# A change to a kernel

A Trainium2 kernel in raw Bass. Each change is traced through the code before it is run; then its result is given, and at the end why.

## The inputs

From the reference program:

~~~python
D_MODEL = 1024
BATCH = 1
SEQ = 512
DEPTH = 1
DEC_BATCH = 8
DEC_SEQ = 16
PAST_LEN = 1024
CHUNK = 64
CONV_W = 4
LRU_WIDTH = 1024
LRU_HEADS = 8
LRU_BLOCK = LRU_WIDTH // LRU_HEADS
LRU_C = 8.0
D_INNER = 2 * D_MODEL
SSD_HEAD_DIM = 64
SSD_HEADS = D_INNER // SSD_HEAD_DIM
SSD_GROUPS = 4
HEADS_PER_GROUP = SSD_HEADS // SSD_GROUPS
D_STATE = 128
SSD_CONV_DIM = D_INNER + 2 * SSD_GROUPS * D_STATE
N_BRANCH = 2
FFN_DIM = 2816
EPS = 1e-6
IN_COLS = 2 * LRU_WIDTH + D_INNER + SSD_CONV_DIM + SSD_HEADS + N_BRANCH * D_MODEL
kernel_name = 'hybrid_rglru_ssd_macaron_stream_step'
~~~

The reference program's inputs, by name, type and shape:

~~~text
x_prompt: float32 [1, 512, 1024]
x_sample: float32 [8, 16, 1024]
state_lru_conv: float32 [1, 8, 3, 1024]
state_lru_h: float32 [1, 8, 1024]
state_ssd_conv: float32 [1, 8, 3, 3072]
state_ssd_h: float32 [1, 8, 32, 64, 128]
norm_ffn1_g: float32 [1, 1024]
ffn1_w_up: float32 [1, 1024, 5632]
ffn1_w_down: float32 [1, 2816, 1024]
norm_mix_g: float32 [1, 1024]
w_in: float32 [1, 1024, 9248]
b_gate: float32 [1, 2048]
lru_conv_w: float32 [1, 4, 1024]
lru_conv_b: float32 [1, 1024]
lru_w_rg: float32 [1, 8, 128, 128]
lru_b_rg: float32 [1, 1024]
lru_w_ig: float32 [1, 8, 128, 128]
lru_b_ig: float32 [1, 1024]
lru_lambda: float32 [1, 1024]
ssd_conv_w: float32 [1, 4, 3072]
ssd_conv_b: float32 [1, 3072]
ssd_dt_bias: float32 [1, 32]
ssd_A_log: float32 [1, 32]
ssd_D: float32 [1, 32]
ssd_norm_g: float32 [1, 2048]
w_br_lru: float32 [1, 1024, 1024]
w_br_ssd: float32 [1, 2048, 1024]
w_out: float32 [1, 1024, 1024]
norm_ffn2_g: float32 [1, 1024]
ffn2_w_up: float32 [1, 1024, 5632]
ffn2_w_down: float32 [1, 2816, 1024]
norm_final_g: float32 [1024]
~~~

## The kernel

This version passes the check below. Parts that the changes do not touch are left out, as marked.

~~~python
from contextlib import ExitStack
import concourse.bass as bass
from concourse import mybir
F32 = mybir.dt.float32
F32R = mybir.dt.float32r
ACT = mybir.ActivationFunctionType
ALU = mybir.AluOpType
P = 128
D_MODEL = 1024
SEQ, DEC_B, DEC_L = 512, 8, 16
TOK = SEQ + DEC_B * DEC_L
HALF = TOK // 2
KT = D_MODEL // P
NT = TOK // P
FFN = 2816
FFN_GROUPS = [8, 8, 6]
HEADS, HD, NS = 32, 64, 128
GROUPS, HPG = 4, 8
# ... lines 19 to 22 left out
HIST = 3
BLOCKS, BLOCK = TOK // DEC_L, HIST + DEC_L
LAST = SEQ // DEC_L - 1
TAIL = HIST * (1 + DEC_B)
# ... lines 27 to 33 stand in the diff
U_DT, O_DT = U_FFN1 + FFN_UNITS, O_FFN1 + FFN_UNITS
U_GL, O_GL = U_DT + 1, O_DT + 1
U_LRU, O_LRU = U_GL + 1, O_GL + 1
# ... lines 37 to 51 left out
GATE_AFTER = 2
# ... lines 53 to 59 left out
        before, beside, behind, beside_last, middle, late = FILL[g]
# ... lines 61 to 75 left out
U_AT, O_AT = {("gl", 0): U_GL}, {("gl", 0): O_GL}
U_OUT, O_OUT = U_GRP, O_GRP
for name, units, outs in mixer_order():
    U_AT[name], O_AT[name] = U_OUT, O_OUT
    U_OUT, O_OUT = U_OUT + units, O_OUT + outs
U_FFN2, O_FFN2 = U_OUT + KT, O_OUT + KT
U_END, O_FIN = U_FFN2 + FFN_UNITS, O_FFN2 + FFN_UNITS
TAIL_OUTS = 2
STACK = 4
TAIL_DMAS = 4 * STACK + 2
NORM_AT = 2
GBUF_AT = {name: n for n, name in enumerate(
# ... lines 88 to 90 left out
V_LCW, V_BR, V_BI, V_LAM, V_NF1, V_NMIX, V_NF2, V_SNG, V_BG = (128 + x for x in (0, 32, 40, 48, 56, 64, 72, 80, 96))
V_NFIN = 128 + 112
V_SET1, V_END = 120, 248
SQG = PAIRS + 1
SQ_X, SQ_MIX, SQ_GRP, SQ_FFN2, SQ_FIN = 0, NT, NT + KT, NT + KT + GROUPS * SQG, NT + 2 * KT + GROUPS * SQG
# ... lines 96 to 110 left out
N_PARAMS, N_CONST = 25, 17
SEMAPHORES = """const x_half xin0 xin1 xin2 xin3 xin4 params w_in0 w_in1 w_hi_done w_lo_done out_ready out_free
sq_clear sq_done sq_part sq_added sq_summed ln_ready rs_act rs_step xn_done xh_done xl_done raw_v ff_th ff_s ff_hi ff_lo start_v start_a g1_in w_part0 w_part1 w_part2 w_part_hi w_part_lo g1_mm g1_cp hist_mm vec_mm
# ... lines 114 to 119 stand in the diff
def stacked(rows, c):
    return rows.rearrange("r (j c n) -> c r j n", c=STACK, n=P)[c]
def halves(ap):
    return ap.rearrange("p (h c) -> p h c", h=2)
def sampled(ap):
    return ap.rearrange("p (b c) -> p b c", b=DEC_B)
def layer(nc, x_prompt, x_sample, state_lru_conv, state_lru_h, state_ssd_conv, state_ssd_h,
# ... lines 127 to 133 left out
    with ctx:
        def sb(stack, name, shape, dt=F32):
            return stack.enter_context(nc.sbuf_tensor(name, shape, dt))
# ... lines 137 to 142 left out
        resid = sb(ctx, "resid", [P, KT, TOK])
        with ExitStack() as lru:
            yl_hi = sb(lru, "yl_hi", [P, KT, TOK], F32R)
        with ExitStack() as over:
            acc_ssd = sb(over, "acc_ssd", [P, KT, TOK])
# ... lines 148 to 153 stand in the diff
        w_hi = sb(ctx, "w_hi", [P, 2, KT, P], F32R)
        w_lo = sb(ctx, "w_lo", [P, 2, KT, P], F32R)
        ident = sb(ctx, "ident", [P, P])
        ones = sb(ctx, "ones", [P, P])
        le_mask = sb(ctx, "le_mask", [P, 2, P])
# ... lines 159 to 168 left out
        h_tail = sb(ctx, "h_tail", [P, 1 + DEC_B, KT])
        head_row = sb(ctx, "head_row", [P, 3, HEADS])
        eps_col = sb(ctx, "eps_col", [P, 1])
# ... lines 172 to 177 stand in the diff
        g1 = sb(ctx, "g1", [P, KT])
        with ExitStack() as sc:
            x_rows = sb(sc, "x_rows", [P, NT, D_MODEL])
        act_hi = sb(ctx, "act_hi", [P, KT, TOK], F32R)
        act_lo = sb(ctx, "act_lo", [P, KT, TOK], F32R)
        with ExitStack() as sc:
# ... lines 184 to 188 left out
            ff_t = sb(sc, "ff_t", [P, TOK])
            ff_a = sb(sc, "ff_a", [P, TOK])
            ff_g = sb(sc, "ff_g", [P, TOK])
            ff_h = sb(sc, "ff_h", [P, TOK])
            with ExitStack() as first:
                hist_rows = sb(first, "hist_rows", [STACK * DEC_B * HIST, CONV_TILES // STACK, P])
# ... lines 195 to 200 stand in the diff
        mix = ExitStack()
        ext = sb(mix, "ext", [P, BLOCKS, BLOCK])
# ... lines 203 to 220 left out
        with ExitStack() as sc:
# ... lines 222 to 234 left out
            after = sb(sc, "after", [P, HPG, P])
# ... lines 236 to 241 left out
        pu = [ctx.enter_context(nc.psum_tensor(f"pu{i}", [P, 2, 512], F32)) for i in range(2)]
        pn = [ctx.enter_context(nc.psum_tensor(f"pn{i}", [P, 2, 512], F32)) for i in range(2)]
# ... lines 244 to 252 left out
        def v(col, n=1):
            return vec[:, bass.ds(col, n)]
# ... lines 255 to 261 left out
        h_src = state_ssd_h[0].rearrange("b (q two) p n -> q (two p) b n", two=2)
        h_dst = ssd_h_s[0].rearrange("b (q two) p n -> q (two p) b n", two=2)
# ... lines 264 to 271 stand in the diff
            def load(k, base, per, i, src, nk=KT, wide=False):
                side = (base + k) % 2
                if not (isinstance(i, int) and base + per * i + k < 2):
                    sp.wait_ge(s["w_lo_done"], per * i + (base + k - 1))
                dst = w_raw[:, side, 0:nk, :]
                if wide:
                    dst = w_raw[:, side, :, :].rearrange("p (k two) c -> p k (two c)", two=2)
                sp.dma_start(dst, src).then_inc(s[f"w_in{side}"], 16)
            def cols(w, c, k0=0, nk=KT, width=P):
# ... lines 281 to 290 stand in the diff
                    tile0 += n
            for t in range(NT):
                src = x_prompt[0, t * P:(t + 1) * P, :] if t < NT - 1 else x_sample.rearrange("b l d -> (b l) d")
                sp.dma_start(x_rows[:, t, :], src).then_inc(s[f"xin{t}"], 16)
            for c in range(4):
                sp.dma_start(w_raw[:, 0, 2 * c:2 * c + 2, :], cols(ffn1_w_up[0], 0, 2 * c, 2)).then_inc(
# ... lines 297 to 350 left out
        def _(pool):
# ... lines 352 to 491 left out
            def load_merge(m):
                last = GBUF_AT["gl", KT - 1] if m == KT - 2 else max(n for name, n in GBUF_AT.items() if name[1] == m)
# ... lines 494 to 506 left out
            for c in range(STACK):
                last, rest = slice(c * TAIL, c * TAIL + HIST), slice(c * TAIL + HIST, (c + 1) * TAIL)
# ... lines 509 to 517 left out
        def _(pe):
# ... lines 519 to 534 left out
            def unit(ub, ob, per_u, per_o, i, hi, lo, nk=KT, ready=None, amid=None):
                pe.wait_ge(s["w_lo_done"], i * per_u + (ub + 1))
                open_out(i * per_o + ob)
                products(out(ob), ub % 2, [(t, t) for t in range(nk)], hi, lo, ready, amid)
# ... lines 539 to 541 left out
                    ins = pe.matmul(pn[0][:, h, 0:HALF], ones[:, :], rvar[:, h * HALF:(h + 1) * HALF],
                                    start=True, stop=True)
                ins.then_inc(s["sq_summed"], 1)
# ... lines 545 to 560 stand in the diff
                    with pe.Fori(0, KT // 2 - (1 if last else 0)) as i:
                        for k in range(2):
                            unit(ud + k, od + k, 2, 2, i, mid_hi, mid_lo, n, ready=hidden if k == 0 else None)
# ... lines 564 to 569 stand in the diff
                    ins = pe.matmul(fin_sums[:, t:t + 1], rvar[:, t * P:(t + 1) * P], ones[:, 0:1], start=True, stop=True)
                ins.then_inc(s["fin_sum"], 1)
            def last_unit(u, o, hi, lo, nk):
                pe.wait_ge(s["w_lo_done"], u + 1)
# ... lines 574 to 585 left out
            def first_unit():
                open_out(O_FFN1)
                dst = out(O_FFN1)
# ... lines 589 to 598 left out
            def first_rows():
                pe.wait_ge(s["params"], 16 * N_PARAMS)
                pe.wait_ge(s["g1_cp"], 1)
                n = STACK * DEC_B * HIST
                for j in range(CONV_TILES // STACK):
                    ins = pe.transpose(pn[1][:, j // 4, (j % 4) * n:(j % 4 + 1) * n],
                                       hist_rows[:, j, :], ident[0:n, 0:n])
                ins.then_inc(s["hist_mm"], 1)
                pe.wait_ge(s["rs_act"], 1)
                pe.wait_ge(s["rs_step"], 1)
                pe.transpose(pn[0][:, 0, 0:P], vec_rows[:, 0, :], ident[:, :]).then_inc(s["gates_mm"], 1)
                pe.transpose(pn[0][:, 0, P:P + V_SET1], vec_rows[0:V_SET1, 1, :], ident[0:V_SET1, 0:V_SET1])
                n = DEC_B * KT
                pe.transpose(pn[0][:, 1, 0:n], h0_rows[:, :], ident[0:n, 0:n]).then_inc(s["vec_mm"], 1)
# ... lines 613 to 848 left out
        def _(act):
            def cut_weights(u, per, i):
                side = u % 2
                act.wait_ge(s[f"w_in{side}"], i * (8 * per) + 16 * (u // 2 + 1))
                act.activation(w_hi[:, side, :, :], w_raw[:, side, :, :], ACT.Copy).then_inc(s["w_hi_done"], 1)
# ... lines 854 to 856 left out
            def square_tile(sq, side, src, dst=None):
                if not (isinstance(sq, int) and sq < 2):
                    act.wait_ge(s["sq_added"], sq - 1)
                act.activation(dst or squares[:, side, 0:src.shape[1]], src, ACT.Square).then_inc(s["sq_done"], 1)
            def norm_rstd(n, scale, tmp=rtmp[:, :], between=None):
# ... lines 862 to 869 left out
                act.activation(rstd[:, :], tmp, ACT.Exp, scale=-0.5).then_inc(s["rs_act"], 1)
            def norm_cut(k):
                act.wait_ge(s["xn_done"], XN_MIX + k + 1)
# ... lines 873 to 879 stand in the diff
                        act.activation(ff_t[:, :], ff_g[:, :], ACT.Tanh, scale=0.5).then_inc(s["ff_th"], 1)
# ... lines 881 to 907 stand in the diff
                        act.wait_ge(s["out_free"], od + k + 1)
                        square_tile(SQ_FIN + k, 0, resid[:, k, :])
                        act.activation(x_gain[:, k, :], resid[:, k, :], ACT.Copy, scale=v(V_NFIN + k)).then_inc(s["fin_g"], 1)
                        act.wait_ge(s["sq_added"], SQ_FIN + KT - 2)
                        for h in range(2):
                            part = slice(h * HALF, (h + 1) * HALF)
# ... lines 914 to 916 left out
                                token_root(0)
                                act.wait_ge(s["out_free"], O_FIN)
# ... lines 919 to 924 stand in the diff
                act.activation(fin[:, 2, cols], fin[:, 1, cols], ACT.Sqrt).then_inc(s["fin_a"], 1)
            act.dma_start(g1_rows[:, :], norm_ffn1_g[0].rearrange("(k p) -> k p", p=P)).then_inc(s["g1_in"], 16)
            def cut_part(c):
                act.wait_ge(s[f"w_part{c}" if c < 3 else "w_in0"], 16)
                act.activation(w_hi[:, 0, 2 * c:2 * c + 2, :], w_raw[:, 0, 2 * c:2 * c + 2, :], ACT.Copy).then_inc(
# ... lines 930 to 948 left out
            def lru_decay():
                lam = vec[:, V_LAM:V_LAM + KT]
                act.wait_ge(s["start_v"], 1)
                act.activation(lam_t[:, 0, :], lam, ACT.Abs).then_inc(s["start_a"], 1)
                act.wait_ge(s["start_a"], 1)
                act.activation(lam_t[:, 1, :], lam_t[:, 0, :], ACT.Exp, scale=-1.0).then_inc(s["start_a"], 1)
                act.wait_ge(s["start_v"], 2)
                act.activation(lam_t[:, 3, :], lam_t[:, 2, :], ACT.Ln).then_inc(s["start_a"], 1)
# ... lines 957 to 966 left out
            def to_ext(o, n, dst, w, bias):
                pair = pu[o % 2][:, :, 0:HALF].rearrange("p h (b c) -> p h b c", c=DEC_L)
# ... lines 969 to 1239 left out
            with act.Fori(0, KT // 2) as i:
                for k in range(2):
# ... lines 1242 to 1244 left out
                    act.activation(feature_tile(x_hi, i * 2 + k), feature_tile(resid, i * 2 + k), ACT.Copy,
                                   scale=v(i * 2 + (V_NF2 + k))).then_inc(s["xh_done"], 1)
            ffn(U_FFN2, O_FFN2, 22, 2 + GROUPS, act_hi, True)
            def rows_out(t, banks):
                act.wait_ge(s["out_ready"], O_FIN + t + 1)
                act.wait_ge(s["fin_v"], 5 if t < 2 else 10)
                act.activation(y_out[:, t, 0:banks * 512].rearrange("p (b c) -> p b c", b=banks), fin_at[t][:, 0:banks, :], ACT.Copy,
                               scale=fin[:, 5, t:t + 1]).then_inc(s["y_a"], 1)
# ... lines 1253 to 1258 left out
        def _(dve):
            def stt(dst, a, scalar, b, op0, op1):
                return dve.scalar_tensor_tensor(out=dst, in0=a, scalar=scalar, in1=b, op0=op0, op1=op1)
            def cut_weights(u, per, i):
                side = u % 2
                dve.wait_ge(s["w_hi_done"], i * per + (u + 1))
                dve.tensor_tensor(w_lo[:, side, :, :], w_raw[:, side, :, :], w_hi[:, side, :, :].bitcast(F32),
                                  ALU.subtract).then_inc(s["w_lo_done"], 1)
# ... lines 1267 to 1277 left out
            def norm_scale(n, scale, t=rtmp[:, :], between=None, amid=None):
                var, r = rvar[:, :], rstd[:, :]
                def step(j, ins):
# ... lines 1281 to 1292 left out
            def norm_tile(k):
# ... lines 1294 to 1296 left out
                stt(squares[:, k % 2, :], resid[:, k, :], v(V_NMIX + k), rstd[:, :], ALU.mult, ALU.mult).then_inc(s["xn_done"], 1)
            def norm_rest(k):
                dve.wait_ge(s["xh_done"], XH_MIX + (k + 1))
                dve.tensor_tensor(act_lo[:, k, :], squares[:, k % 2, :], act_hi[:, k, :].bitcast(F32),
                                  ALU.subtract).then_inc(s["xl_done"], 1)
            def scale_raw(o):
                dve.wait_ge(s["out_ready"], o + 1)
                dve.tensor_tensor(out(o), out(o), halves(rstd[:, :]), ALU.mult).then_inc(s["raw_v"], 1)
# ... lines 1305 to 1312 stand in the diff
                            cut_weights(uu + 2, 2, i)
                        dve.wait_ge(s["ff_th"], i + (cc + 1))
# ... lines 1315 to 1333 stand in the diff
                        r = halves(feature_tile(resid, i * 2 + k))
                        stt(r, out(od + k), 0.25, r, ALU.mult, ALU.add).then_inc(s["out_free"], 1)
                        if gi == len(FFN_GROUPS) - 1:
                            add_square(i * 2 + ((SQ_FIN if final else SQ_MIX) + k), k)
                            if not final:
# ... lines 1339 to 1349 stand in the diff
                            part = slice(h * HALF, (h + 1) * HALF)
                            r = resid[:, KT - 1, part]
                            if h == 0:
                                dve.wait_ge(s["fin_half"], 1)
                                stt(r, out(O_FIN - 1)[:, h, :], 0.25, r, ALU.mult, ALU.add).then_inc(s["fin_r"], 1)
                            else:
                                token_scale(0)
                                dve.wait_ge(s["out_ready"], O_FIN)
                                stt(r, out(O_FIN - 1)[:, h, :], 0.25, r, ALU.mult, ALU.add).then_inc(s["out_free"], 1)
# ... lines 1359 to 1364 stand in the diff
                chained("fin_v", 5 * part, dve.tensor_scalar(fin[:, 1, cols], fin_sums[:, cols], 1.0 / D_MODEL, EPS, ALU.mult, ALU.add), 1)
            def token_scale(part):
                f = [fin[:, k, (slice(0, 2), slice(2, NT))[part]] for k in range(6)]
                dve.wait_ge(s["fin_a"], part + 1)
# ... lines 1369 to 1372 left out
            def chained(name, base, ins, j):
                ins.then_inc(s[name], 1)
                dve.wait_ge(s[name], base + j)
            def lru_decay():
# ... lines 1377 to 1386 left out
                chained("start_v", 0, dve.tensor_tensor(lt[7], lt[7], lt[6], ALU.add), 8)
                chained("start_v", 0, dve.tensor_scalar(lru_c[:, :], lt[7], -4.0, None, ALU.mult), 9)
# ... lines 1389 to 1397 stand in the diff
                for two in range(2):
                    half = slice(two * HD, (two + 1) * HD)
                    dve.tensor_copy(d_skip[half, :], d_row[half, two::2])
                dve.wait_ge(s["vec_mm"], 1)
                dve.tensor_copy(h0_lru[:, :, :].rearrange("p k b -> p b k"), pn[0][:, 1, 0:KT * DEC_B].rearrange("p (b k) -> p b k", b=DEC_B))
                chained("start_v", 0, dve.tensor_copy(vec[:, :], pn[0][:, 0, 0:V_END]), 1)
# ... lines 1404 to 1416 left out
            for k in range(KT):
                if k % 2 == 0:
                    c = k // 2
                    dve.wait_ge(s["w_part_hi"] if c < 3 else s["w_hi_done"], c + 1 if c < 3 else 1)
                    part = slice(2 * c, 2 * c + 2)
# ... lines 1422 to 1431 left out
            dve.tensor_tensor(halves(dt_raw[:, :]), out(O_DT)[0:HEADS], halves(rstd[0:HEADS, :]), ALU.mult).then_inc(s["out_free"], 1)
# ... lines 1433 to 1438 left out
            dve.tensor_scalar(gl_buf[0], gl_buf[0], 1.0, None, ALU.add).then_inc(s["out_free"], 1)
# ... lines 1440 to 1554 left out
                    dve.tensor_scalar(gl_buf[m], gl_buf[m], 1.0, None, ALU.add).then_inc(s["out_free"], 1)
# ... lines 1556 to 1604 left out
                    dve.tensor_tensor(halves(acc), halves(rstd[:, :]), out(o), ALU.mult).then_inc(s["out_free"], 1)
# ... lines 1606 to 1610 left out
                    dve.tensor_tensor(halves(br_t), halves(rstd[:, :]), out(o), ALU.mult).then_inc(s["out_free"], 1)
# ... lines 1612 to 1615 left out
                    dve.tensor_tensor(halves(acc), halves(acc), out(o), ALU.add).then_inc(s["out_free"], 1)
# ... lines 1617 to 1830 left out
                        halves(feature_tile(x_res, i * 2 + k)), ALU.mult, ALU.add).then_inc(s["out_free"], 1)
# ... lines 1832 to 1868 left out
~~~

## The check

Each version is built for the chip and then run in the instruction-level simulator with its race detector on. The run must end, and the outputs must be finite and agree with the reference within bounds. A version can fail by a data race, a semaphore race, a deadlock, NaN or inf, wrong values, a read of memory that it has not written, or a refusal by the build. The simulator fills memory that was never written with NaN and refuses most reads of bytes that still belong to an earlier tile.

## Change 1, to the kernel above

~~~diff
--- before.py
+++ after.py
@@ -27,7 +27,18 @@
 EPS = 1e-6
 TINY = 1e-30
 GELU_C, GELU_A = 0.7978845608028654, 0.044715
-UP_UNITS = [2 * n for n in FFN_GROUPS]
+PLAIN = [8, 0, 0]
+UP_UNITS = [2 * n for n in PLAIN]
+RUNS = tuple((f, gi) for f in range(2) for gi in range(len(FFN_GROUPS)) if not PLAIN[gi])
+RUN_AT = {run: sum(FFN_GROUPS[gi] for _, gi in RUNS[:n]) for n, run in enumerate(RUNS)}
+KH = KT // 2
+Q_PER, C_PER, SUM_PER, CUT_PER, U_PER = 7, 4, 3, 5, 2
+Q1, Q5, Q6, Q2, Q7, Q3, Q4 = range(1, 8)
+C_G1, C_S3, C_S2, C_UP1 = range(1, 5)
+SUM_A, SUM_S2, SUM_S4 = range(1, 4)
+CUT_S2, CUT_W1, CUT_S31, CUT_S4, CUT_W22 = range(1, 6)
+U_UP2, U_GATE2 = 1, 2
+TN_AT = 2
 FFN_UNITS = sum(UP_UNITS) + 8 * len(FFN_GROUPS)
 PRE_OUTS = NT
 U_FFN1, O_FFN1 = 0, PRE_OUTS
@@ -114,6 +125,7 @@
 hist_in ext_in conv tail_in wg_in gates_mm lru_v lru_a htail_in spill e_out es_in0 es_in1 yl_hi_done yl_lo_done
 dt_v dt_a dt_p after_v da_in0 da_in1 xb_th xb_out z_th ssd_p ssd_a ssd_v bseq
 h0_in0 h0_in1 hs_step old_mm old_cp c_split fs_mm fs_cp ns_mm ns_v hs_out0 hs_out1 hp_mm hp_cp hp_out yz yn_hi_done yn_lo_done br_s gl_th gl_mul gl_out0 gl_out1 gl_in gl_next gl_last gs_add gs_out
+tn_x tn_t tn_v tn_hi tn_lo bn_v bn_hi bn_lo st_in0 st_in1 st_sum st_hi st_lo st_q st_c st_u
 ma_in0 ma_in1 ma_in2 ma_in3 mg_b mg_v mh_done ml_done reload tail_mm tail_cp tails_out fin_half fin_r fin_sq fin_add fin_g fin_sum fin_a fin_v y_a y_v y_dma""".split()
 def feature_tile(buf, i):
     return buf[:, bass.ds(i, 1), :].rearrange("p o n -> p (o n)")
@@ -148,6 +160,8 @@
             es = sb(over, "es", [P, 2, PAIRS, P])
             h0_a = sb(over, "h0_a", [P, 2, DEC_B, NS])
             h0_b = sb(over, "h0_b", [P, 2, DEC_B, NS])
+        with ExitStack() as over:
+            xq = sb(over, "xq", [P, 2, KT, TOK])
         x_hi = sb(ctx, "x_hi", [P, KT, TOK], F32R)
         x_lo = sb(ctx, "x_lo", [P, KT, TOK], F32R)
         w_raw = sb(ctx, "w_raw", [P, 2, KT, P])
@@ -172,6 +186,8 @@
         ln_col = sb(ctx, "ln_col", [P, 1])
         squares = sb(ctx, "squares", [P, 2, TOK])
         rstd = sb(ctx, "rstd", [P, TOK])
+        with ExitStack() as over:
+            s_raw = sb(over, "s_raw", [P, 2, TOK])
         rtmp = sb(ctx, "rtmp", [P, TOK])
         rvar = sb(ctx, "rvar", [P, TOK])
         xss = sb(ctx, "xss", [P, NT])
@@ -195,6 +211,13 @@
                 h0_rows = sb(first, "h0_rows", [DEC_B * KT, P])
                 vec_rows = sb(first, "vec_rows", [P, 2, P])
                 g1_rows = sb(first, "g1_rows", [KT, P])
+            with ExitStack() as seven:
+                s_hi = sb(seven, "s_hi", [P, 3, KH, P], F32R)
+                t_hi = sb(seven, "t_hi", [P, 4, KH, HALF], F32R)
+                with ExitStack() as over:
+                    t_raw = sb(over, "t_raw", [P, 4, KH, HALF])
+                t_lo = sb(seven, "t_lo", [P, 4, KH, HALF], F32R)
+                s_lo = sb(seven, "s_lo", [P, 3, KH, P], F32R)
             y_out = sb(sc, "y_out", [P, NT, D_MODEL])
             fin = sb(sc, "fin", [P, 8, NT])
             x_gain = sb(sc, "x_gain", [P, KT, TOK])
@@ -264,8 +287,25 @@
         hp_dst = ssd_h_p[0, 0].rearrange("(q two) p n -> (two p) q n", two=2)
         def ffn_plan(u, o, ci):
             for gi, n in enumerate(FFN_GROUPS):
-                yield gi, n, u, o, ci, u + 2 * n, o + 2 * n
-                u, o, ci = u + 2 * n + KT, o + 2 * n + KT, ci + n
+                ups = UP_UNITS[gi]
+                yield gi, n, u, o, ci, u + ups, o + ups
+                u, o, ci = u + ups + KT, o + ups + KT, ci + n
+        def run_of(u, gi):
+            return RUN_AT.get((int(u != U_FFN1), gi))
+        def raw_blocks(m):
+            w1, w2 = ((w_raw[:, a, :, :].rearrange("p (s k) c -> p s k c", s=2) for a in range(2)) if m % 2 == 0 else
+                      (xq[:, a, 0:KH, HALF:HALF + 2 * P].rearrange("p k (s c) -> p s k c", s=2) for a in range(2)))
+            both = w_raw[:, :, 0:KH, :] if m % 2 == 0 else xq[:, :, 0:KH, HALF:HALF + P]
+            return w1, w2, both
+        def banks(m):
+            o = O_FFN2 if m >= RUN_AT[1, 1] else O_FFN1
+            return (pu[o % 2], pu[(o + 1) % 2]) if m % 2 == 0 else (pn[0], pn[1])
+        def side(m, other=0):
+            return ((U_FFN2 if m >= RUN_AT[1, 1] else U_FFN1) + other) % 2
+        def sums(i):
+            return s_raw[:, i, 0:KH * P].rearrange("p (k c) -> p k c", k=KH)
+        def more_sums(i):
+            return squares[:, i, 0:KH * P].rearrange("p (k c) -> p k c", k=KH)
         block = ctx.enter_context(nc.Block())
         @block.sync
         def _(sp):
@@ -281,10 +321,27 @@
                 return w[k0 * P:(k0 + nk) * P, bass.ds(c, width)].rearrange("(k p) c -> p k c", p=P)
             def load_ffn(u, o, ci, w_up, w_down, first):
                 tile0 = 0
-                for gi, n, uu, _, _, ud, _ in ffn_plan(u, o, ci):
-                    with sp.Fori(1 if first and gi == 0 else 0, n) as i:
-                        for k in range(2):
-                            load(k, uu, 2, i, cols(w_up, i * P + (tile0 * P + k * FFN)))
+                for gi, n, uu, oo, _, ud, _ in ffn_plan(u, o, ci):
+                    run = run_of(u, gi)
+                    if run is None:
+                        with sp.Fori(1 if first and gi == 0 else 0, n) as i:
+                            for k in range(2):
+                                load(k, uu, 2, i, cols(w_up, i * P + (tile0 * P + k * FFN)))
+                        read = oo + 2 * n
+                    else:
+                        for i in range(n):
+                            m = run + i
+                            if i == 0:
+                                sp.wait_ge(s["w_lo_done"], uu)
+                            elif i == 1 and gi == 1:
+                                sp.wait_ge(s["out_ready"], read)
+                            else:
+                                sp.wait_ge(s["st_lo"], CUT_PER * (m - 2) + CUT_W22)
+                            w1, w2, _ = raw_blocks(m)
+                            gate, up = (tile0 + i) * P, FFN + (tile0 + i) * P
+                            for dst, c, k0 in ((w2[:, 1], up, 0), (w1[:, 0], gate, 0), (w2[:, 0], up, KH), (w1[:, 1], gate, KH)):
+                                sp.dma_start(dst, cols(w_up, c, k0, KH)).then_inc(s[f"st_in{m % 2}"], 16)
+                        sp.wait_ge(s["st_lo"], CUT_PER * (run + n - 2) + CUT_W22)
                     with sp.Fori(0, KT // 2) as i:
                         for k in range(2):
                             load(k, ud, 2, i, cols(w_down, i * (2 * P) + k * P, tile0, n), n)
@@ -545,16 +602,22 @@
             def ffn(u, o, ci, x_hi, x_lo, mid_hi, mid_lo, xh0, between, after):
                 cut = ("xh_done", "xl_done", xh0, 0)
                 for gi, n, uu, ou, cc, ud, od in ffn_plan(u, o, ci):
+                    run = run_of(u, gi)
+                    if run is not None:
+                        if gi == 1:
+                            fill_flags(int(u != U_FFN1))
+                        for i in range(n):
+                            pair(run + i, cc + i, i, ou)
+                        pe.wait_ge(s["ff_s"], 2 * (cc + n - 1))
                     if gi == 0:
                         if u == U_FFN1:
                             first_unit()
                         else:
                             unit(uu, ou, 2, 2, 0, x_hi, x_lo, ready=cut, amid={5: between})
                         unit(uu + 1, ou + 1, 2, 2, 0, x_hi, x_lo)
-                    with pe.Fori(1 if gi == 0 else 0, n) as i:
-                        for k in range(2):
-                            unit(uu + k, ou + k, 2, 2, i, x_hi, x_lo)
-                    if gi == 0:
+                        with pe.Fori(1, n) as i:
+                            for k in range(2):
+                                unit(uu + k, ou + k, 2, 2, i, x_hi, x_lo)
                         after()
                     hidden = ("ff_hi", "ff_lo", cc, n - 2)
                     last = u == U_FFN2 and gi == len(FFN_GROUPS) - 1
@@ -564,6 +627,55 @@
                     if last:
                         unit(ud + KT - 2, od + KT - 2, 0, 0, 0, mid_hi, mid_lo, n)
                         last_unit(ud + KT - 1, od + KT - 1, mid_hi, mid_lo, n)
+            def fill_flags(f):
+                pe.wait_ge(s["tn_lo"], KH * (f + 1))
+                pe.wait_ge(s["bn_lo"], KH * (f + 1))
+                if f == 0:
+                    pe.wait_ge(s["start_v"], 1)
+                else:
+                    pe.wait_ge(s["tail_cp"], TAIL_OUTS)
+                    pe.wait_ge(s["rs_step"], 4 * (GROUPS + 2) + 4)
+                for bank in (pn[1][:, 0, 0:HALF], pn[0][:, 0, 0:HALF]):
+                    pe.matmul(bank, w_hi[:, side(RUN_AT[f, 1], 1), 0, :], x_hi[:, KH, 0:HALF], start=True, stop=True)
+            def seventh(dst, hi, lo, b_hi, b_lo, start, stop):
+                for k in range(KH):
+                    for w, a in ((hi, b_hi), (lo, b_hi), (hi, b_lo)):
+                        ins = pe.matmul(dst, w(k), a(k), start=start and k == 0 and w is hi and a is b_hi,
+                                        stop=stop and k == KH - 1 and a is b_lo, skip_group_check=True)
+                ins.then_inc(s["st_q"], 1)
+            def pair(m, tile, i, ob):
+                two, one = banks(m)
+                up1, x, g1_, g2 = two[:, 0, 0:HALF], two[:, 1, 0:HALF], one[:, 0, 0:HALF], one[:, 1, 0:HALF]
+                def wt(buf, side, k0):
+                    return lambda k: buf[:, side, k0 + k, :]
+                def xt(buf, k0, h):
+                    return lambda k: buf[:, k0 + k, h * HALF:(h + 1) * HALF]
+                def tt(buf, j):
+                    return lambda k: buf[:, j, k, :]
+                def q(dst, w, a, start=False, stop=False):
+                    seventh(dst, wt(w_hi if w[0] == "w" else s_hi, *w[1:]), wt(w_lo if w[0] == "w" else s_lo, *w[1:]),
+                            xt(x_hi, *a[1:]) if a[0] == "x" else tt(t_hi, a[1]),
+                            xt(x_lo, *a[1:]) if a[0] == "x" else tt(t_lo, a[1]), start, stop)
+                pe.wait_ge(s["st_lo"], CUT_PER * m + CUT_W1)
+                if i == 0:
+                    pe.wait_ge(s["out_free"], ob - 1)
+                elif i > 1:
+                    pe.wait_ge(s["ff_s"], 2 * (tile - 1))
+                q(x, ("w", side(m), 0), ("x", 0, 0), start=True, stop=True)
+                pe.wait_ge(s["st_lo"], CUT_PER * m + CUT_S31)
+                if i == 0:
+                    pe.wait_ge(s["out_free"], ob)
+                q(g2, ("s", 1, 0), ("t", 0), start=True, stop=True)
+                pe.wait_ge(s["st_c"], C_PER * m + C_G1)
+                q(x, ("s", 2, 0), ("t", 1), stop=True)
+                q(g1_, ("w", side(m), KH), ("x", KH, 0), stop=True)
+                pe.wait_ge(s["st_c"], C_PER * m + C_S2)
+                q(x, ("s", 0, 0), ("t", 2), stop=True)
+                pe.wait_ge(s["st_lo"], CUT_PER * m + CUT_S4)
+                q(g2, ("w", side(m, 1), KH), ("x", KH, 1), stop=True)
+                pe.wait_ge(s["st_lo"], CUT_PER * m + CUT_W22)
+                pe.wait_ge(s["st_c"], C_PER * m + C_UP1)
+                q(up1, ("w", side(m, 1), 0), ("t", 3), stop=True)
             def token_sums(part):
                 pe.wait_ge(s["fin_add"], part + 1)
                 for t in ((0, 1), (2, 3, 4))[part]:
@@ -873,7 +985,9 @@
                 act.activation(act_hi[:, k, :], squares[:, k % 2, :], ACT.Copy).then_inc(s["xh_done"], 1)
             def ffn(u, o, ci, n_norm, mid_hi, final):
                 norm_rstd(n_norm, 1.0 / D_MODEL)
+                f = int(final)
                 for gi, n, uu, ou, cc, ud, od in ffn_plan(u, o, ci):
+                    run = run_of(u, gi)
                     def up_pair(i):
                         take(uu, ou, 2, 2, i)
                         act.wait_ge(s["out_free"], i * 2 + (ou + 1))
@@ -881,27 +995,61 @@
                         take(uu + 1, ou + 1, 2, 2, i)
                         act.wait_ge(s["out_free"], i * 2 + (ou + 2))
                         act.activation(feature_tile(mid_hi, i), ff_h[:, :], ACT.Copy).then_inc(s["ff_hi"], 1)
-                    if gi == 0:
-                        up_pair(0)
-                    with act.Fori(1 if gi == 0 else 0, n) as i:
-                        up_pair(i)
-                    if gi == 0 and not final:
-                        lru_decay()
+                    if run is None:
+                        for i in range(n):
+                            up_pair(i)
+                            if TN_AT <= i < TN_AT + KH:
+                                k = i - TN_AT
+                                act.wait_ge(s["tn_v"], KH * f + k + 1)
+                                act.activation(t_hi[:, :, k, :], t_raw[:, :, k, :], ACT.Copy).then_inc(s["tn_hi"], 1)
+                    else:
+                        for i in range(n):
+                            seven_pair(run + i, cc + i, i, mid_hi, i == n - 1, ud, ou)
+                        act.wait_ge(s["ff_s"], 2 * (cc + n))
+                        act.activation(mid_hi[:, n - 1, :], ff_h[:, :], ACT.Copy).then_inc(s["ff_hi"], 1)
                     last = final and gi == len(FFN_GROUPS) - 1
                     if last:
                         act.wait_ge(s["tails_out"], 16 * TAIL_DMAS)
-                    with act.Fori(0, KT // 2 - (1 if last else 0)) as i:
-                        for k in range(2):
+                    def down(i, k, ahead=True):
+                        if ahead:
                             take(ud + k, od + k, 2, 2, i)
-                            if gi == len(FFN_GROUPS) - 1:
-                                act.wait_ge(s["out_free"], i * 2 + (od + k + 1))
-                                square_tile(i * 2 + ((SQ_FIN if final else SQ_MIX) + k), k, feature_tile(resid, i * 2 + k))
-                                if final:
-                                    act.activation(feature_tile(x_gain, i * 2 + k), feature_tile(resid, i * 2 + k), ACT.Copy,
-                                                   scale=v(i * 2 + (V_NFIN + k))).then_inc(s["fin_g"], 1)
-                                else:
-                                    act.activation(feature_tile(x_hi, i * 2 + k), feature_tile(resid, i * 2 + k), ACT.Copy,
-                                                   scale=v(i * 2 + (V_NMIX + k))).then_inc(s["xh_done"], 1)
+                        else:
+                            act.wait_ge(s["out_ready"], i * 2 + (od + k + 1))
+                        if gi == len(FFN_GROUPS) - 1:
+                            act.wait_ge(s["out_free"], i * 2 + (od + k + 1))
+                            square_tile(i * 2 + ((SQ_FIN if final else SQ_MIX) + k), k, feature_tile(resid, i * 2 + k))
+                            if final:
+                                act.activation(feature_tile(x_gain, i * 2 + k), feature_tile(resid, i * 2 + k), ACT.Copy,
+                                               scale=v(i * 2 + (V_NFIN + k))).then_inc(s["fin_g"], 1)
+                            else:
+                                act.activation(feature_tile(x_hi, i * 2 + k), feature_tile(resid, i * 2 + k), ACT.Copy,
+                                               scale=v(i * 2 + (V_NMIX + k))).then_inc(s["xh_done"], 1)
+                    def half_tiles(k):
+                        act.wait_ge(s["bn_v"], 2 * (KH * f + k) + 1)
+                        act.activation(x_hi[:, k, 0:HALF], squares[:, 0, 0:HALF], ACT.Copy).then_inc(s["bn_hi"], 1)
+                        act.wait_ge(s["bn_v"], 2 * (KH * f + k) + 2)
+                        act.activation(x_hi[:, KH + k, :], squares[:, 1, :], ACT.Copy).then_inc(s["bn_hi"], 1)
+                    if gi == 0:
+                        for j in range(KH):
+                            half_tiles(j)
+                            down(j // 2, j % 2)
+                            if j == 1 and not final:
+                                lru_decay()
+                    if gi < len(FFN_GROUPS) - 1:
+                        with act.Fori(KH // 2 if gi == 0 else 0, KT // 2 - 1) as i:
+                            for k in range(2):
+                                down(i, k)
+                        m = run_of(u, gi + 1)
+                        cut_s2(m)
+                        down(KT // 2 - 1, 0, False)
+                        cut_w1(m)
+                        cut_s31(m)
+                        down(KT // 2 - 1, 1, False)
+                        cut_s4(m)
+                    else:
+                        with act.Fori(0, KT // 2 - (1 if last else 0)) as i:
+                            for k in range(2):
+                                down(i, k)
                     if last:
                         act.activation(ln_col[:, :], eps_col[:, :], ACT.Sqrt).then_inc(s["ln_ready"], 1)
                         k = KT - 2
@@ -919,6 +1067,58 @@
                             act.activation(squares[:, 1, part], resid[:, KT - 1, part], ACT.Square).then_inc(s["fin_sq"], 1)
                             act.activation(x_gain[:, KT - 1, part], resid[:, KT - 1, part], ACT.Copy,
                                            scale=v(V_NFIN + KT - 1)).then_inc(s["fin_g"], 1)
+            def cut_s2(m):
+                act.wait_ge(s["st_sum"], SUM_PER * m + SUM_S2)
+                act.activation(s_hi[:, 2, :, :], more_sums(0), ACT.Copy).then_inc(s["st_hi"], 1)
+            def cut_w1(m):
+                act.wait_ge(s[f"st_in{m % 2}"], 64 * (m // 2 + 1))
+                act.activation(w_hi[:, side(m), :, :].rearrange("p (s k) c -> p s k c", s=2), raw_blocks(m)[0], ACT.Copy).then_inc(s["st_hi"], 1)
+            def cut_s31(m):
+                act.wait_ge(s["st_sum"], SUM_PER * m + SUM_A)
+                act.activation(s_hi[:, 0:2, :, :].rearrange("p s k c -> p s (k c)"), s_raw[:, :, 0:KH * P], ACT.Copy).then_inc(s["st_hi"], 1)
+            def cut_s4(m):
+                act.wait_ge(s["st_sum"], SUM_PER * m + SUM_S4)
+                act.activation(w_hi[:, side(m, 1), KH:KT, :], more_sums(1), ACT.Copy).then_inc(s["st_hi"], 1)
+            def cut_w22(m):
+                act.activation(w_hi[:, side(m, 1), 0:KH, :], raw_blocks(m)[1][:, 0], ACT.Copy).then_inc(s["st_hi"], 1)
+            def seven_pair(m, tile, i, mid_hi, end, ud, ob):
+                two, one = banks(m)
+                up1, x, g1_, g2 = two[:, 0, 0:HALF], two[:, 1, 0:HALF], one[:, 0, 0:HALF], one[:, 1, 0:HALF]
+                def q(step):
+                    act.wait_ge(s["st_q"], Q_PER * m + step)
+                q(Q1)
+                if i == 0:
+                    act.wait_ge(s["out_free"], ob)
+                act.activation(g1_, x, ACT.Copy).then_inc(s["st_c"], 1)
+                if i:
+                    act.wait_ge(s["ff_s"], 2 * tile)
+                    act.activation(mid_hi[:, i - 1, :], ff_h[:, :], ACT.Copy).then_inc(s["ff_hi"], 1)
+                cut_w22(m)
+                q(Q5)
+                if m:
+                    act.wait_ge(s["st_u"], U_PER * m)
+                act.activation(ff_g[:, HALF:TOK], g2, ACT.Copy).then_inc(s["st_c"], 1)
+                q(Q6)
+                act.activation(ff_g[:, 0:HALF], x, ACT.Copy).then_inc(s["st_c"], 1)
+                if end:
+                    q(Q2)
+                    cut_weights(ud, 0, 0)
+                else:
+                    cut_s2(m + 1)
+                    q(Q2)
+                    cut_w1(m + 1)
+                q(Q7)
+                act.activation(up1, x, ACT.Copy).then_inc(s["st_c"], 1)
+                if not end:
+                    cut_s31(m + 1)
+                    q(Q3)
+                    cut_s4(m + 1)
+                act.wait_ge(s["st_u"], U_PER * m + U_GATE2)
+                act.wait_ge(s["ff_s"], 2 * tile)
+                act.activation(halves(ff_t[:, :]), one[:, :, 0:HALF], ACT.Tanh, scale=0.5).then_inc(s["ff_th"], 1)
+                if end:
+                    q(Q4)
+                    cut_weights(ud + 1, 0, 0)
             def token_root(part):
                 cols = (slice(0, 2), slice(2, NT))[part]
                 act.wait_ge(s["fin_v"], 5 * part + 1)
@@ -1305,8 +1505,10 @@
             def ffn(u, o, ci, n_norm, mid_hi, mid_lo, final):
                 norm_scale(n_norm, 1.0 / D_MODEL)
                 dve.wait_ge(s["rs_step"], n_norm * 4 + 4)
+                f = int(final)
                 for gi, n, uu, ou, cc, ud, od in ffn_plan(u, o, ci):
-                    def up_pair(i, first=False):
+                    run = run_of(u, gi)
+                    def up_pair(i, first=False, amid=None):
                         take(uu, ou, 2, 2, i, not first)
                         dve.tensor_tensor(halves(ff_g[:, :]), halves(rstd[:, :]), out(ou), ALU.mult).then_inc(s["out_free"], 1)
                         if first:
@@ -1315,19 +1517,51 @@
                         stt(ff_a[:, :], ff_t[:, :], 1.0, ff_g[:, :], ALU.add, ALU.mult).then_inc(s["ff_s"], 1)
                         dve.wait_ge(s["ff_s"], i * 2 + (2 * cc + 1))
                         dve.tensor_tensor(ff_a[:, :], ff_a[:, :], rstd[:, :], ALU.mult).then_inc(s["ff_s"], 1)
+                        if amid:
+                            amid()
                         take(uu + 1, ou + 1, 2, 2, i)
                         dve.wait_ge(s["ff_s"], i * 2 + (2 * cc + 2))
                         dve.tensor_tensor(halves(ff_h[:, :]), halves(ff_a[:, :]), out(ou + 1), ALU.mult).then_inc(s["out_free"], 1)
                         dve.wait_ge(s["ff_hi"], i + (cc + 1))
                         dve.tensor_tensor(feature_tile(mid_lo, i), ff_h[:, :], feature_tile(mid_hi, i).bitcast(F32),
                                           ALU.subtract).then_inc(s["ff_lo"], 1)
-                    if gi == 0:
-                        up_pair(0, True)
-                    with dve.Fori(1 if gi == 0 else 0, n) as i:
-                        up_pair(i)
-                    if gi == 0 and not final:
-                        first_rows()
-                        lru_decay()
+                    def gain(k):
+                        return v(V_NF2 + k) if final else g1[:, k:k + 1]
+                    def normed(k):
+                        for j in range(2):
+                            ins = stt(squares[:, j, :], resid[:, k + KH * j, :], gain(k + KH * j), rstd[:, :], ALU.mult, ALU.mult)
+                        chained("tn_x", KH * f, ins, k + 1)
+                    def token_sums_raw(k):
+                        if k:
+                            dve.wait_ge(s["tn_v"], KH * f + k)
+                        normed(k)
+                        t1, t2, t3, t4 = (t_raw[:, j, k, :] for j in range(4))
+                        b11, b12 = squares[:, 0, 0:HALF], squares[:, 0, HALF:TOK]
+                        b21, b22 = squares[:, 1, 0:HALF], squares[:, 1, HALF:TOK]
+                        dve.tensor_tensor(t1, b11, b12, ALU.subtract)
+                        base = 2 * (KH * f + k)
+                        chained("tn_t", base, dve.tensor_tensor(t3, b22, b12, ALU.subtract), 1)
+                        chained("tn_t", base, stt(t2, t3, -1.0, b11, ALU.mult, ALU.subtract), 2)
+                        stt(t4, t2, -1.0, b21, ALU.mult, ALU.subtract).then_inc(s["tn_v"], 1)
+                    def token_sums_lo(k):
+                        dve.wait_ge(s["tn_hi"], KH * f + k + 1)
+                        dve.tensor_tensor(t_lo[:, :, k, :], t_raw[:, :, k, :], t_hi[:, :, k, :].bitcast(F32),
+                                          ALU.subtract).then_inc(s["tn_lo"], 1)
+                    if run is None:
+                        for i in range(n):
+                            lo_of = i - TN_AT - 1
+                            up_pair(i, i == 0, (lambda: token_sums_lo(lo_of)) if 0 <= lo_of < KH else None)
+                            if TN_AT <= i < TN_AT + KH:
+                                if i == TN_AT and final:
+                                    dve.wait_ge(s["tails_out"], 16 * TAIL_DMAS)
+                                    dve.wait_ge(s["hp_out"], 16 * GROUPS)
+                                token_sums_raw(i - TN_AT)
+                    else:
+                        for i in range(n):
+                            seven_pair(run + i, cc + i, i, mid_hi, mid_lo, i == n - 1, ud)
+                        seven_out(run + n - 1, cc + n - 1)
+                        cut_weights(ud + 1, 0, 0)
+                        seven_lo(cc + n - 1, mid_hi, mid_lo, n - 1)
                     last = final and gi == len(FFN_GROUPS) - 1
                     def down(i, k, ahead=True):
                         take(ud + k, od + k, 2, 2, i, ahead)
@@ -1339,11 +1573,51 @@
                                 dve.wait_ge(s["xh_done"], i * 2 + (XH_RAW + k + 1))
                                 stt(feature_tile(x_lo, i * 2 + k), feature_tile(resid, i * 2 + k), v(i * 2 + (V_NMIX + k)),
                                     feature_tile(x_hi, i * 2 + k).bitcast(F32), ALU.mult, ALU.subtract).then_inc(s["xl_done"], 1)
-                    if gi == len(FFN_GROUPS) - 1:
+                    def half_tiles(k):
+                        if k == 0:
+                            dve.wait_ge(s["out_ready"], od)
+                            dve.wait_ge(s["tn_v"], KH * f + KH)
+                        else:
+                            dve.wait_ge(s["bn_lo"], KH * f + k)
+                        part = slice(0, HALF)
+                        stt(squares[:, 0, part], resid[:, k, part], gain(k), rstd[:, part], ALU.mult, ALU.mult).then_inc(s["bn_v"], 1)
+                        stt(squares[:, 1, :], resid[:, k + KH, :], gain(k + KH), rstd[:, :], ALU.mult, ALU.mult).then_inc(s["bn_v"], 1)
+                    def half_tiles_lo(k):
+                        part = slice(0, HALF)
+                        dve.wait_ge(s["bn_hi"], 2 * (KH * f + k) + 1)
+                        dve.tensor_tensor(x_lo[:, k, part], squares[:, 0, part], x_hi[:, k, part].bitcast(F32), ALU.subtract)
+                        dve.wait_ge(s["bn_hi"], 2 * (KH * f + k) + 2)
+                        dve.tensor_tensor(x_lo[:, k + KH, :], squares[:, 1, :], x_hi[:, k + KH, :].bitcast(F32),
+                                          ALU.subtract).then_inc(s["bn_lo"], 1)
+                    if gi == 0:
+                        for j in range(KH):
+                            half_tiles(j)
+                            half_tiles_lo(j)
+                            down(j // 2, j % 2)
+                            if j == 1 and not final:
+                                first_rows()
+                                lru_decay()
+                    if gi < len(FFN_GROUPS) - 1:
+                        with dve.Fori(KH // 2 if gi == 0 else 0, KT // 2 - 1) as i:
+                            for k in range(2):
+                                down(i, k)
+                        m = run_of(u, gi + 1)
+                        add_blocks(m)
+                        cut_s2(m)
+                        down(KT // 2 - 1, 0, False)
+                        cut_w1(m)
+                        cut_s31(m)
+                        down(KT // 2 - 1, 1, False)
+                    else:
                         clear_sum(GROUPS + 2 if final else 0)
-                    with dve.Fori(0, KT // 2 - (1 if last else 0)) as i:
-                        for k in range(2):
-                            down(i, k)
+                        if not final:
+                            dve.wait_ge(s["const"], N_CONST)
+                            dve.wait_ge(s["st_q"], Q_PER * (run + n))
+                            dve.tensor_tensor(after[:, :, :], le_mask[:, 0:1, :].to_broadcast([P, HPG, P]),
+                                              ident[:, :].unsqueeze(1).to_broadcast([P, HPG, P]), ALU.subtract).then_inc(s["after_v"], 1)
+                        with dve.Fori(0, KT // 2 - (1 if last else 0)) as i:
+                            for k in range(2):
+                                down(i, k)
                     if last:
                         down(KT // 2 - 1, 0, False)
                         for h in range(2):
@@ -1359,6 +1633,71 @@
                             dve.wait_ge(s["fin_sq"], h + 1)
                             dve.tensor_tensor(rvar[:, part], rvar[:, part], squares[:, 1, part], ALU.add).then_inc(s["fin_add"], 1)
                             token_var(h)
+            def add_blocks(m):
+                w1, w2, both = raw_blocks(m)
+                base = SUM_PER * m
+                dve.wait_ge(s[f"st_in{m % 2}"], 64 * (m // 2 + 1))
+                if m in RUN_AT.values():
+                    dve.wait_ge(s["bn_lo"], KH * (1 + (m >= RUN_AT[1, 1])))
+                if m:
+                    dve.wait_ge(s["st_lo"], CUT_PER * (m - 1) + CUT_S4)
+                pair_sums = s_raw[:, :, 0:KH * P].rearrange("p s (k c) -> p s k c", k=KH)
+                chained("st_sum", base, dve.tensor_tensor(pair_sums, both, w2[:, 1:2].to_broadcast([P, 2, KH, P]), ALU.add), SUM_A)
+                chained("st_sum", base, dve.tensor_tensor(more_sums(0), sums(1), w1[:, 0], ALU.add), SUM_S2)
+                dve.tensor_tensor(more_sums(1), more_sums(0), w1[:, 1], ALU.add).then_inc(s["st_sum"], 1)
+            def cut_done(m, step):
+                dve.wait_ge(s["st_hi"], CUT_PER * m + step)
+            def cut_s2(m):
+                cut_done(m, CUT_S2)
+                dve.tensor_tensor(s_lo[:, 2, :, :], more_sums(0), s_hi[:, 2, :, :].bitcast(F32), ALU.subtract).then_inc(s["st_lo"], 1)
+            def cut_w1(m):
+                cut_done(m, CUT_W1)
+                dve.tensor_tensor(w_lo[:, side(m), :, :].rearrange("p (s k) c -> p s k c", s=2), raw_blocks(m)[0],
+                                  w_hi[:, side(m), :, :].bitcast(F32).rearrange("p (s k) c -> p s k c", s=2), ALU.subtract).then_inc(s["st_lo"], 1)
+            def cut_s31(m):
+                cut_done(m, CUT_S31)
+                dve.tensor_tensor(s_lo[:, 0:2, :, :].rearrange("p s k c -> p s (k c)"), s_raw[:, :, 0:KH * P],
+                                  s_hi[:, 0:2, :, :].bitcast(F32).rearrange("p s k c -> p s (k c)"), ALU.subtract).then_inc(s["st_lo"], 1)
+            def cut_s4(m):
+                cut_done(m, CUT_S4)
+                dve.tensor_tensor(w_lo[:, side(m, 1), KH:KT, :], more_sums(1), w_hi[:, side(m, 1), KH:KT, :].bitcast(F32), ALU.subtract).then_inc(s["st_lo"], 1)
+            def cut_w22(m):
+                cut_done(m, CUT_W22)
+                dve.tensor_tensor(w_lo[:, side(m, 1), 0:KH, :], raw_blocks(m)[1][:, 0], w_hi[:, side(m, 1), 0:KH, :].bitcast(F32), ALU.subtract).then_inc(s["st_lo"], 1)
+            def seven_gate(m, tile):
+                dve.wait_ge(s["ff_th"], tile + 1)
+                dve.wait_ge(s["ff_s"], 2 * tile)
+                stt(halves(ff_a[:, :]), halves(ff_t[:, :]), 1.0, banks(m)[1][:, :, 0:HALF], ALU.add, ALU.mult).then_inc(s["ff_s"], 1)
+            def seven_out(m, tile):
+                seven_gate(m, tile)
+                dve.wait_ge(s["st_q"], Q_PER * m + Q4)
+                dve.wait_ge(s["ff_s"], 2 * tile + 1)
+                dve.wait_ge(s["ff_lo"], tile)
+                stt(halves(ff_h[:, :]), halves(ff_a[:, :]), -1.0, banks(m)[0][:, :, 0:HALF], ALU.mult, ALU.mult).then_inc(s["ff_s"], 1)
+            def seven_lo(tile, mid_hi, mid_lo, j):
+                dve.wait_ge(s["ff_hi"], tile + 1)
+                dve.tensor_tensor(mid_lo[:, j, :], ff_h[:, :], mid_hi[:, j, :].bitcast(F32), ALU.subtract).then_inc(s["ff_lo"], 1)
+            def seven_pair(m, tile, i, mid_hi, mid_lo, end, ud):
+                two, one = banks(m)
+                if i:
+                    seven_out(m - 1, tile - 1)
+                cut_s4(m)
+                if i:
+                    seven_lo(tile - 1, mid_hi, mid_lo, i - 1)
+                cut_w22(m)
+                if end:
+                    cut_weights(ud, 0, 0)
+                else:
+                    add_blocks(m + 1)
+                    cut_s2(m + 1)
+                    cut_w1(m + 1)
+                dve.wait_ge(s["st_c"], C_PER * m + C_UP1)
+                x, g2 = two[:, 1, 0:HALF], one[:, 1, 0:HALF]
+                dve.tensor_tensor(x, x, ff_g[:, HALF:TOK], ALU.add).then_inc(s["st_u"], 1)
+                dve.wait_ge(s["st_q"], Q_PER * m + Q3)
+                dve.tensor_tensor(g2, g2, ff_g[:, 0:HALF], ALU.add).then_inc(s["st_u"], 1)
+                if not end:
+                    cut_s31(m + 1)
             def token_var(part):
                 cols = (slice(0, 2), slice(2, NT))[part]
                 dve.wait_ge(s["fin_sum"], part + 1)
@@ -1389,9 +1728,6 @@
                 for n, (a, b) in enumerate(((V_SCW, V_SCB + 24), (V_BR, V_BI + KT), (V_SNG, V_BG + 2 * KT))):
                     chained("start_v", 0, dve.tensor_scalar(vec[:, a:b], vec[:, a:b], 0.5, None, ALU.mult), 10 + n)
             def first_rows():
-                dve.wait_ge(s["const"], N_CONST)
-                dve.tensor_tensor(after[:, :, :], le_mask[:, 0:1, :].to_broadcast([P, HPG, P]),
-                                  ident[:, :].unsqueeze(1).to_broadcast([P, HPG, P]), ALU.subtract).then_inc(s["after_v"], 1)
                 dve.wait_ge(s["hist_mm"], 1)
                 dve.tensor_copy(tail[:, :, HIST:TAIL].rearrange("p (b c) w -> p b c w", b=2),
                                 pn[1][:, :, 0:384].rearrange("p b (c w) -> p b c w", c=16))
~~~

### Trace

1. Hunks in order.
 - Constants: `PLAIN`, `RUNS`, `RUN_AT`, step counts. `FFN_UNITS` falls from 68 to 40.
 - Semaphores: 16 `tn_*`, `bn_*`, `st_*` names.
 - SBUF overlays: `xq` over `x_hi`/`x_lo`; `s_raw` over `rtmp`/`rvar`; `s_hi`, `t_hi`, `t_raw`/`t_lo` where the `first` rows and later `y_out`, `x_gain` lie, with `s_lo` behind them.
 - Helpers `raw_blocks`, `banks`, `side`, `sums`.
 - SP: four quarter loads per pair, into `w_raw` or `xq`.
 - PE: `fill_flags`, `seventh`, `pair` on `pu`, `pn`.
 - ACT and DVE: sums, cuts, `seven_pair`, `half_tiles`; `first_rows` and `lru_decay` move after two down units; the `after` write moves to group 2.

2. Plan numbers. `RUN_AT` is (0,1):0, (0,2):8, (1,1):14, (1,2):22. In FFN1 group 0 has units 0..15 up and 16..23 down; group 1 has `uu=ud=24`; group 2 has 32. All offsets are even, so `side` and `banks` agree with the parity of `ud` and `ou`.

3. Is the algebra right? Loads give w1=(A11,A12) from gate, w2[0]=u2 and w2[1]=u1 from up. With A21=-u1, A22=-u2: `s_raw[0]`=A11+u1=S3, `s_raw[1]`=u1+u2=-S1, `more_sums(0)`=-S2, `more_sums(1)`=A12-S2=S4.

4. Step 3 leaves a sign on S2. Token side: t1=b11-b12=-T1, t3=T3, t2=-t3-b11=-T2, t4=-t2-b21=T4. The product of `s` 2 and `t` 1 is (-S2)(-T2)=P6, and `s` 1 with `t` 0 is (-S1)(-T1)=P5. Signs cancel.

5. Assembly. x=P1; g1 gets a copy plus A12·B21=C11. x+=P6 is U2, saved in `ff_g[:, 0:HALF]`; x+=P7 is U3. up1=U3+u2·T4=C21. g2=P5+S4·B22+U2=C12. x=U3+P5=C22. Both up blocks are negative, and `seven_out` multiplies by -1.0. The gate needs no rstd, because `normed` and `half_tiles` apply it. Consistent with the 0.25 residual scale.

6. has_written. g1 and up1 accumulate on ACT-written data. The Trainium skill's PSUM page says ACT writes leave the bits alone, so they must be set beforehand. Even m: `two[:,0]` and `one[:,0]` are `pu` banks whose bits for columns 0:320 were set by down outputs. Odd m: `fill_flags` writes `pn[1][:,0]` and `pn[0][:,0]` with M=128, N=320. `start=True` later touches only `[:,1]`, a different 2 KiB bank, so the bits survive all odd pairs. Closed.

7. `fill_flags` operands: the other side's slot 0 holds the last down unit's weights, cut before that unit ran. ACT next rewrites it in `cut_w22(m)` behind `q(Q1)`, which follows on PE. `x_hi[:, KH]` is behind `bn_lo`. In FFN1 `pn` is released by `start_v` 1, which on DVE follows the history and h0 copies.

8. Bank conflicts within a pair.
 - ACT reads x after Q1, while PE runs Q5 in g2; Q6 waits `C_G1`.
 - ACT reads g2 after Q5; PE writes x or g1.
 - ACT reads x after Q6; PE is in Q2; Q7 waits `C_S2`, and as count 3 this also covers the g2 copy before Q3.
 - DVE adds into x after `C_UP1` while PE is at g2 or up1.
 - DVE adds into g2 after Q3; PE then writes up1. Tanh waits `U_GATE2`, the gate waits `ff_th`, and the output waits Q4.
 No same-bank pair remains.

9. Across pairs. i=0 waits `out_free` ob-1 for x (bank pair of ob-2), then ob for g2. i=1 uses `pn`. Middle i=4, tile 12 waits `ff_s` 22; tile 10 ends at 2·10+2=22. Before the downs PE waits 2(cc+n-1)=30, which frees the `pu` pair of tile 14; tile 15 is in `pn`. Closed by the line `pe.wait_ge(s["ff_s"], 2 * (cc + n - 1))`.

10. Weight buffers. S2(m+1) is cut after Q6, W1 after Q2, S31 after Q7, S4 after Q3, W22(m+1) after Q1(m+1), hence after Q4(m). Each follows the last PE read of its bytes; DVE's lo cut follows `st_hi`. Both engines keep the order S2, W1, S31, S4, W22. First pair: W1 goes to side 0 after unit 22 is out, S4 to side 1 after unit 23.

11. Raw loads. m=0 waits `w_lo_done` 24; m=1 waits `out_ready` for all group-0 ups, then overwrites columns 320..575 of tiles 0..3 of `x_hi` and `x_lo`. Does anything read these columns later? `pair` reads tiles 0..3 only at half 0, and tiles 4..7 at both halves. `half_tiles` writes columns 0:320 there. No. m=2 waits `st_lo` 5. m=14 needs `st_in0` 512: eight even loads of 64. The set for m+2 is issued only after m was waited for, so partial DMA counts cannot mix. Down loads wait W22 of the last even pair.

12. Sum buffers. `add_blocks(m+1)` overwrites `s_raw` and `squares` after `st_lo` 5m+4, past every reader of S31 and S4. For first pairs `bn_lo` covers `squares`. `clear_sum` comes after the last pair on DVE.

13. Token sums. DVE forms k=0..3 at i=2..5; ACT cuts them after the same `up_pair`; the lo cut is in `up_pair` 3..6. `t_lo` replaces `t_raw` at equal addresses elementwise, behind `tn_hi`. `tn_t` counts 2(KH·f+k)+1, +2 match. `half_tiles(j)` reads resid j and j+4 before `down` changes tile j, so the norm sees old values.

14. Overlays: the `first` rows take 4096+512+1024+512=6144 bytes, just the 6144 of `s_hi`, so early `t_hi` misses them. `s_hi` is first written after `vec_mm` was met on DVE. `x_gain` overlaps `t_hi`/`t_lo`, but is written only after down outputs, which follow all pairs on PE. `after` waits `st_q` 98 = 7·14. Other mixer buffers in that region, and their early loads, are left out; the printed lines show no clash. FFN2 waits `tails_out` and `hp_out` before the first `t_raw`.

15. Deadlock? Pair m on DVE: output of m-1 (Q4(m-1) needs W22(m-1) and UP1), S4(m) (ACT cut it at Q3(m-1)), lo of m-1 (ACT copies after Q1(m), ready through W1(m)), W22(m), sums of m+1 (SP waits W22(m-1)), S2, W1, the adds. ACT waits in the same order. At the end ACT cuts `ud` after Q2; SP has loaded it behind W22(run+n-2); `ud+1` waits `w_lo_done` of `ud` units. `add_blocks(0)` needs unit 23 cut, done at `take` of unit 21. No cycle. `lru_decay` moves alike on ACT and DVE.

16. Legality: sums use at most three free dimensions; each DVE op has one PSUM input; PSUM writes are fp32; no Pool access to PSUM.

17. The riskiest new access is the odd pairs' DMA into `xq` over live activation buffers, closed by `sp.wait_ge(s["out_ready"], read)` and by half-0 reads only. The remaining risk is unprinted users of the overlaid scratch and the numeric bound. Forecast: it passes.

Verdict before the run: it passes the check (chance of passing: 80 in 100).

### Result

The version passed the check. It also gave the right result on a Trainium2 chip.

## Why change 1 passed

A near version failed with a data race:

~~~text
PsumBankConflict: PSUM bank conflict (core 0): DVE READ(pu0) and the earlier PE WRITE(pu0) both use PSUM bank 1, partitions 0-31, and nothing orders them: the earlier instruction is PE instruction #1220 and engine DVE is only synchronized with PE instructions through #1206.
Prior Instruction I-1578 :  PE Matmult out=[dt.float32@pu0_set+512:[[1024, 128], [1, 320]]] in=[dt.float32r@x_lo_set+1920:[[5120, 128], [1, 320]], dt.float32r@w_hi_set+384:[[2048, 128], [1, 128]]] start_tensor_calc=False stop_tensor_calc=True tile_size=(128, 128) tile_position=(0, 0)  update:S[st_q]++1
[cut]
~~~

From that version to this one (the hunks that bear on the fault; 6 others are left out):

~~~diff
--- before.py
+++ after.py
@@ -299,5 +299,8 @@
             return w1, w2, both
         def banks(m):
-            return (pu[0], pu[1]) if m % 2 == 0 else (pn[0], pn[1])
+            o = O_FFN2 if m >= RUN_AT[1, 1] else O_FFN1
+            return (pu[o % 2], pu[(o + 1) % 2]) if m % 2 == 0 else (pn[0], pn[1])
+        def side(m, other=0):
+            return ((U_FFN2 if m >= RUN_AT[1, 1] else U_FFN1) + other) % 2
         def sums(i):
             return s_raw[:, i, 0:KH * P].rearrange("p (k c) -> p k c", k=KH)
@@ -1002,5 +1005,5 @@
                     else:
                         for i in range(n):
-                            seven_pair(run + i, cc + i, i, mid_hi, i == n - 1, ud)
+                            seven_pair(run + i, cc + i, i, mid_hi, i == n - 1, ud, ou)
                         act.wait_ge(s["ff_s"], 2 * (cc + n))
                         act.activation(mid_hi[:, n - 1, :], ff_h[:, :], ACT.Copy).then_inc(s["ff_hi"], 1)
@@ -1076,8 +1079,8 @@
             def cut_s4(m):
                 act.wait_ge(s["st_sum"], SUM_PER * m + SUM_S4)
-                act.activation(w_hi[:, 1, KH:KT, :], more_sums(1), ACT.Copy).then_inc(s["st_hi"], 1)
+                act.activation(w_hi[:, side(m, 1), KH:KT, :], more_sums(1), ACT.Copy).then_inc(s["st_hi"], 1)
             def cut_w22(m):
-                act.activation(w_hi[:, 1, 0:KH, :], raw_blocks(m)[1][:, 0], ACT.Copy).then_inc(s["st_hi"], 1)
-            def seven_pair(m, tile, i, mid_hi, end, ud):
+                act.activation(w_hi[:, side(m, 1), 0:KH, :], raw_blocks(m)[1][:, 0], ACT.Copy).then_inc(s["st_hi"], 1)
+            def seven_pair(m, tile, i, mid_hi, end, ud, ob):
                 two, one = banks(m)
                 up1, x, g1_, g2 = two[:, 0, 0:HALF], two[:, 1, 0:HALF], one[:, 0, 0:HALF], one[:, 1, 0:HALF]
@@ -1085,4 +1088,6 @@
                     act.wait_ge(s["st_q"], Q_PER * m + step)
                 q(Q1)
+                if i == 0:
+                    act.wait_ge(s["out_free"], ob)
                 act.activation(g1_, x, ACT.Copy).then_inc(s["st_c"], 1)
                 if i:
~~~

The hand-over from the last down outputs to the first seven-product pair is the easiest place to break. `O_FFN1` is `PRE_OUTS`, or `NT` = 5. Each run of FFN1 therefore starts at an odd output number (29, then 37), and output `ob - 1` lies in `pu[0]`.

PE starts Q1 after `pe.wait_ge(s["out_free"], ob - 1)`. This frees output `ob - 2`, in `pu[1]`, but not `ob - 1`. The near version fixed `banks` at `(pu[0], pu[1])`, so x was `pu[0][:, 1]`. The message's PE write matches: `pu0_set+512`, `x_lo_set+1920` (tile 3) and the `st_q` update make it the last matmul of Q1. The DVE read is likely `down(KT // 2 - 1, 1, False)` on output `ob - 1`. The message does not name that line.

Here `(pu[o % 2], pu[(o + 1) % 2])` puts x in `pu[1]`. The later bank, `one`, is `pu[0]`. PE writes g2 there only after `out_free` reaches `ob`. ACT writes g1 there only after the added `act.wait_ge(s["out_free"], ob)`, since Q1 alone implies only `ob - 1`. The rule, that two engines on one bank and quadrant must be ordered, comes from the message and the Trainium skill's PSUM page. The `side` edits do the same for weight slots. They leave FFN1 unchanged, and the parity of `U_FFN2` is not printed.

The trace in hindsight. Step 9 decided it: "i=0 waits `out_free` ob-1 for x (bank pair of ob-2), then ob for g2" is the rule the near version broke. Step 2 supplies the even offsets it needs. The trace never checked ACT's copy into g1 at i=0, which the second `out_free` wait protects. Step 17 named the `xq` loads as riskiest instead. Recounts hold: 68 to 40 units, `ff_s` 22 and 30, `st_in0` 512, 6144 bytes, `st_q` 98. Step 14 rested partly on left-out mixer buffers. The result settles those overlays and the numeric bound for this input.

To carry over. When a staged release frees alternating PSUM buffers by output number, check that the parity of the first output picks the buffer that the earlier wait frees, and that every engine writing the later one waits for its own release.
